# A change to a kernel

A Trainium2 kernel in raw Bass. Each change is traced through the code before it is run; then its result is given, and at the end why.

## The inputs

From the reference program:

~~~python
D_MODEL = 1024
BATCH = 1
SEQ = 1024
DEPTH = 2
CHUNK = 64
Q_BLOCK = 128
ROPE_THETA = 10000.0
NORM_EPS = 1e-6
SUBLN_EPS = 1e-5
N_A_LAYERS = DEPTH // 2
N_B_LAYERS = DEPTH - N_A_LAYERS
MLA_HEADS = D_MODEL // 128
MLA_NOPE = 128
MLA_ROPE = 64
MLA_V = 128
MLA_Q_LORA = 3 * D_MODEL // 8
MLA_KV_LORA = D_MODEL // 4
DIFF_HEADS = D_MODEL // 128
DIFF_HEAD_DIM = 64
DIFF_V_DIM = 2 * DIFF_HEAD_DIM
D_FF = 11 * D_MODEL // 4
CONV_WIDTH = 3
kernel_name = "yoco_mla_diffattn_convffn_trunk"
_drawn_inputs = setup_inputs
def setup_inputs(seed: int = 0) -> dict:
    key = jax.random.key(seed)
    ks = iter(jax.random.split(key, 32))
    def w(shape, fan_in):
        return jax.random.normal(next(ks), shape, jnp.float32) * fan_in ** -0.5
    def gain(shape):
        return 1.0 + 0.02 * jax.random.normal(next(ks), shape, jnp.float32)
    d_lat = MLA_Q_LORA + MLA_KV_LORA + MLA_ROPE
    x = jax.random.normal(next(ks), (BATCH, SEQ, D_MODEL), jnp.float32)
    return {
        "x": x,
        "g_attn_pre": gain((DEPTH, D_MODEL)),
        "g_attn_post": gain((DEPTH, D_MODEL)),
        "g_ffn_pre": gain((DEPTH, D_MODEL)),
        "g_ffn_post": gain((DEPTH, D_MODEL)),
        "mla_w_down": w((N_A_LAYERS, D_MODEL, d_lat), D_MODEL),
        "mla_g_q_lat": gain((N_A_LAYERS, MLA_Q_LORA)),
        "mla_w_uq": w((N_A_LAYERS, MLA_Q_LORA, MLA_HEADS * (MLA_NOPE + MLA_ROPE)), MLA_Q_LORA),
        "mla_g_kv_lat": gain((N_A_LAYERS, MLA_KV_LORA)),
        "mla_w_ukv": w((N_A_LAYERS, MLA_KV_LORA, MLA_HEADS * (MLA_NOPE + MLA_V)), MLA_KV_LORA),
        "mla_w_o": w((N_A_LAYERS, MLA_HEADS * MLA_V, D_MODEL), MLA_HEADS * MLA_V),
        "shared_g_kv": gain((D_MODEL,)),
        "shared_w_kv": w((D_MODEL, DIFF_HEADS * (2 * DIFF_HEAD_DIM + DIFF_V_DIM)), D_MODEL),
        "diff_w_q": w((N_B_LAYERS, D_MODEL, DIFF_HEADS * 2 * DIFF_HEAD_DIM), D_MODEL),
        "diff_lambda": 0.1 * jax.random.normal(next(ks), (N_B_LAYERS, 4, DIFF_HEAD_DIM), jnp.float32),
        "diff_g_subln": gain((N_B_LAYERS, DIFF_V_DIM)),
        "diff_w_o": w((N_B_LAYERS, DIFF_HEADS * DIFF_V_DIM, D_MODEL), DIFF_HEADS * DIFF_V_DIM),
        "ffn_w_up": w((DEPTH, D_MODEL, 2 * D_FF), D_MODEL),
        "ffn_conv_w": w((DEPTH, CONV_WIDTH, 2 * D_FF), CONV_WIDTH),
        "ffn_conv_b": 0.01 * jax.random.normal(next(ks), (DEPTH, 2 * D_FF), jnp.float32),
        "ffn_w_down": w((DEPTH, D_FF, D_MODEL), D_FF),
    }
def setup_inputs(seed=0):
    import zlib
    import numpy as np
    out = dict(_drawn_inputs(seed))
    spreads = {}
    factors = {'g_ffn_post': 3.647,
     'mla_g_q_lat': 2.969,
     'shared_g_kv': 15.326,
     'diff_g_subln': 40.328,
     'ffn_conv_b': 4.783}
    for name, (base, spread) in spreads.items():
        noise = np.random.default_rng([zlib.crc32(name.encode()), seed]).standard_normal(out[name].shape)
        drawn = base * np.exp(spread * noise) if base else spread * noise
        out[name] = __import__('jax').numpy.asarray(drawn.astype(out[name].dtype))
    for name, factor in factors.items():
        out[name] = (out[name] * factor).astype(out[name].dtype)
    return out
~~~

## The kernel

This version passes the check below. Parts that the changes do not touch are left out, as marked.

~~~python
import math
from contextlib import ExitStack
import concourse.bass as bass
from concourse import mybir
F32 = mybir.dt.float32
F32R = mybir.dt.float32r
BF16 = mybir.dt.bfloat16
ALU = mybir.AluOpType
ACT = mybir.ActivationFunctionType
AX = mybir.AxisListType
P = 128
T = 1024
D = 1024
KT = D // P
HB = 512
HEADS = D // 128
PAIRS = HEADS // 2
DFF = 11 * D // 4
HT = DFF // P
QT = 3 * D // 8 // P
KVT = D // 4 // P
LT = QT + KVT + 1
GROUPS = HT // 2
NJ = T // 256
# ... lines 25 to 43 left out
_at = 0
for _name, _n in [("attn_pre0", KT), ("attn_post0", KT), ("ffn_pre0", KT), ("ffn_post0", KT),
                  ("attn_pre1", KT), ("attn_post1", KT), ("ffn_pre1", KT), ("ffn_post1", KT),
                  ("kv", KT), ("q_lat", QT), ("kv_lat", KVT), ("subln", 1)]:
# ... lines 48 to 125 stand in the diff
            count[sort] = count.get(sort, 0) + 1
        if s[0] == "C" and s[2] != "V" and s[3] == 1 and rotated(s):
            count["W"] = count.get("W", 0) + 1
    return out, count
def rotated(s):
    return s[-1] is not None and s[0] == "C" and (s[2] == "E" or ROT["kind"] == "diff")
ROT = {"kind": "mla"}
class Body:
    def __init__(self, kind, order):
        ROT["kind"] = kind
        self.steps, self.n = numbered(order)
        self.release = {}
        for s, c in self.steps:
            if s[0] == "C":
                for u in s[4]:
                    self.release[u] = c.get("C", 0) + 1
    def get(self, k):
# ... lines 143 to 150 stand in the diff
def total(bs, k):
    return bs[0].get(k) + (PAIRS - 1) * bs[1].get(k) + bs[2].get(k)
def trunk(nc, xT, W, small, conv, lam_in, cos_in, sin_in, consts, outT):
    ctx = ExitStack()
    with ctx:
# ... lines 156 to 182 left out
        m["mla"] = dict(
            K=[at("mk0", 12, 2, F32R), at("mk1", 36, 2, F32R)],
            Q=[at("mq0", 14, 2, F32R), at("mq1", 38, 2, F32R)],
            E=at("mqe", 40, 2, F32R), V=at("mv", 22, 4, F32R, [P, 2, KT, 256]),
            PT=at("mpt", 34, 2, F32R), prob=at("mprob", 42, 4), prob1=None,
            raw=at("mraw", 46, 1), t1=at("mt1", 47, 1), sw=at("msw", 48, 1),
            cos=at("mcos", 49, 1), sin=at("msin", 50, 1), ost=at("most", 26, 2, F32R))
        m["diff"] = dict(
            K=[at("dk0", 28, 2, F32R), at("dk1", 30, 2, F32R)],
            Q=[at("dq0", 32, 2, F32R), at("dq1", 34, 2, F32R)],
            V=at("dv", 22, 4, F32R, [P, 2, KT, 256]),
            PT=at("dpt", 26, 2, F32R), prob=at("dprob", 36, 4), prob1=at("dprob1", 40, 2),
# ... lines 195 to 219 left out
        def bank(b, n=1):
            return ps[:, b * HB:(b + n) * HB]
        o_dram = nc.dram_tensor("o_dram", (HEADS, P, 2048), F32, kind="Internal").ap()
        x_dram = nc.dram_tensor("x_dram", (P, KT * T), F32, kind="Internal").ap()
        def sem(name):
            return ctx.enter_context(nc.semaphore(name))
        w_loaded = [sem("w_loaded0"), sem("w_loaded1")]
        w_gained = sem("w_gained")
        w_hi_done, w_split = sem("w_hi_done"), sem("w_split")
        consts_in, mask_in, table_in, par_in, conv_in, x_in, x_spilled, x_out, lam_loaded = (sem(n) for n in (
            "consts_in", "mask_in", "table_in", "par_in", "conv_in", "x_in", "x_spilled", "x_out", "lam_loaded"))
        consts_ready, lam_step, lam_exp = sem("consts_ready"), sem("lam_step"), sem("lam_exp")
        mask_ready, eps_set, lam_mul_done, lam_diff = (sem(n) for n in (
            "mask_ready", "eps_set", "lam_mul_done", "lam_diff"))
        proj_done, proj_out = sem("proj_done"), sem("proj_out")
        a_sq, ss_add, a_stat, a_ln, a_rstd = (sem(n) for n in ("a_sq", "ss_add", "a_stat", "a_ln", "a_rstd"))
        a_normed, x_new, x_sq, x_stat, x_ln, x_rstd = (sem(n) for n in (
            "a_normed", "x_new", "x_sq", "x_stat", "x_ln", "x_rstd"))
        h_f, h_hi, h_lo = sem("h_f"), sem("h_hi"), sem("h_lo")
        l_sq, l_stat, l_ln, l_rstd, l_norm, l_hi, l_lo, l_swap, l_rot1, l_rot2 = (sem(n) for n in (
            "l_sq", "l_stat", "l_ln", "l_rstd", "l_norm", "l_hi", "l_lo", "l_swap", "l_rot1", "l_rot2"))
        sc_done, sc_max, sc_exp, m_rec, m_one, m_done = (sem(n) for n in (
            "sc_done", "sc_max", "sc_exp", "m_rec", "m_one", "m_done"))
        t_done, t_hi, t_lo, pv_done, o_copied, o_sq, o_ln, o_rstd, o_hi, o_lo = (sem(n) for n in (
            "t_done", "t_hi", "t_lo", "pv_done", "o_copied", "o_sq", "o_ln", "o_rstd", "o_hi", "o_lo"))
        c_act, swap_in, r_sin, r_sum, r_hi, r_lo = (sem(n) for n in (
            "c_act", "swap_in", "r_sin", "r_sum", "r_hi", "r_lo"))
        o_stored, o_loaded = sem("o_stored"), sem("o_loaded")
        up_done, dn_done, tap2, tap1, conv_done, silu_done, hid_f, hid_hi, hid_lo, acc_zero, acc_done = (
            sem(n) for n in ("up_done", "dn_done", "tap2", "tap1", "conv_done", "silu_done", "hid_f",
                             "hid_hi", "hid_lo", "acc_zero", "acc_done"))
        block = ctx.enter_context(nc.Block())
        CH = {"lat": 0}
        CH["mla"] = 2 * LT
        CH["wo0"] = CH["mla"] + total(MLA_B, "C")
        CH["diff"] = CH["wo0"] + 2 * KT
        CH["wo1"] = CH["diff"] + total(DIFF_B, "C")
        KINDS = {"mla": MLA_B, "diff": DIFF_B}
        STORED = {"mla": HEADS - 2, "diff": HEADS - 1}
        X_IN = {1: 32, 2: 32, 3: 48, 4: 48}
        SQ0 = {"wo0": 1, "ffn0": 2 + 2 * KT, "wo1": 3 + 3 * KT, "ffn1": 4 + 5 * KT}
        SS = [1 + 2 * KT, 2 + 3 * KT, 3 + 5 * KT, 4 + 6 * KT]
        ASQ0 = {"wo0": 0, "ffn0": 2 * KT, "wo1": 3 * KT, "ffn1": 5 * KT}
        def slot_of(kind, name, parity):
            if kind == "mla":
                return {"E": 1}.get(name, 1 - parity)
            return {"K": 0, "Q": 1}[name]
        def unit_of(kind, prologue, s):
            name, parity = s[2], s[1]
            if kind == "mla":
                if prologue:
                    return 1 if name == "E" else 0
                return {"V": 0, "E": 3}.get(name, 1 + parity)
            if prologue:
                return 0 if name == "K" else 1
            return {"V": 0, "K": 2 + 2 * parity, "Q": 3 + 2 * parity}[name]
        def counts(kind, body, i):
            pro, mid, _ = KINDS[kind]
# ... lines 278 to 286 stand in the diff
        def gain(name, k):
            c = SMALL[name] + k
            return par[:, c:c + 1]
        def half_of(t, k, half):
            return t[:, k, half * HB:(half + 1) * HB]
        def products(pe, out, pairs, done):
            n = len(pairs)
            for i, (wh, wl, xh, xl) in enumerate(pairs):
                pe.matmul(out, wh, xh, start=i == 0, stop=False)
                pe.matmul(out, wh, xl, start=False, stop=False)
                last = pe.matmul(out, wl, xh, start=False, stop=i == n - 1)
            last.then_inc(done, 1)
# ... lines 299 to 301 left out
        def _(sp):
# ... lines 303 to 314 left out
        def _(pool):
# ... lines 316 to 333 left out
            def norm_help(n, first=False, tails=True):
# ... lines 335 to 340 left out
                def tail(i, half, k):
                    pool.wait_ge(h_hi, n * 16 + i + 1)
                    pool.tensor_tensor(half_of(h, 2 * k + 1, half), hf[:, 0, (i % 2) * HB:(i % 2 + 1) * HB],
                                       half_of(h, 2 * k, half).bitcast(F32), ALU.subtract).then_inc(h_lo, 1)
# ... lines 345 to 357 left out
            def attention(kind, before, norm=None):
                u0, ch = UNIT0[kind], CH[kind]
                pro, mid, end = KINDS[kind]
# ... lines 361 to 378 left out
                def body(i, b, n_units, skip):
                    cb = c1 + i * mid.get("C")
                    for u in range(skip, n_units):
                        if u >= 2:
                            free = (proj_done, cb + b.release[u - 2])
                        else:
                            free = (proj_done, cb - mid.get("C") + mid.release[nu - 2 + u])
# ... lines 386 to 394 left out
            def out_product(name, before):
                u0, ch = UNIT0[name], CH[name]
                for u in range(2):
                    split(u, u0 + u, before[u])
                with pool.Fori(1, KT // 2) as q:
                    free = pairs_free(ch, q - 1)
# ... lines 401 to 403 left out
            def ffn(layer, before):
# ... lines 405 to 430 left out
            with pool.Fori(1, LT // 2) as q:
                free = pairs_free(0, q - 1)
                for u in range(2):
                    split(u, 2 * q + u, free[u])
            before = attention("mla", pairs_free(0, LT // 2 - 1))
            before = out_product("wo0", before)
            before = ffn(0, before)
            pool.wait_ge(par_in, 16)
            before = attention("diff", before, norm=2)
            before = out_product("wo1", before)
            before = ffn(1, before)
            norm_help(4, tails=False)
        @block.tensor
        def _(pe):
# ... lines 445 to 456 left out
            def pair_of_units(unit, ch, first_bank_use, norm):
                for half in range(2):
                    for u in range(2):
                        if half == 0:
                            pe.wait_ge(w_split, unit + u + 1)
                        if not first_bank_use:
                            pe.wait_ge(proj_out, ch + 2 * half + u - 3)
                        todo = []
                        for k in range(KT):
                            if norm is not None:
                                wait_h(norm, half, k)
# ... lines 468 to 473 left out
                            last = pe.matmul(out, wl, xh, start=False, stop=final)
                        last.then_inc(proj_done, 1)
            def latents():
# ... lines 477 to 479 left out
                for t in range(QT + KVT):
                    for half in range(2):
                        pe.wait_ge(l_sq, t + 1)
                        pe.matmul(bank((4 if t < QT else 6) + half), ones[:, :], half_of(lat_sq, t % 2, half),
                                  start=t in (0, QT), stop=t in (QT - 1, QT + KVT - 1)).then_inc(l_stat, 1)
            def attention(kind):
                b = m[kind]
                pro, mid, end = KINDS[kind]
# ... lines 488 to 494 stand in the diff
                            o = out[:, tt * 256:(tt + 1) * 256]
                            prs = []
                            if mla:
# ... lines 498 to 508 left out
                            for i, (wh, wl, xh, xl) in enumerate(prs):
                                pe.matmul(o, wh, xh, start=i == 0, stop=False)
                                pe.matmul(o, wh, xl, start=False, stop=False)
                                last = pe.matmul(o, wl, xh, start=False, stop=i == n - 1)
                        last.then_inc(proj_done, 1)
# ... lines 514 to 516 left out
                    if mla:
                        src, k0, kn = {"K": (ckv, QT, KVT), "Q": (cq, 0, QT), "E": (cq, 0, QT)}[name]
                    else:
                        src, k0, kn = h, 0, KT
                    prs = []
                    for k in range(kn):
                        if prologue and not mla:
                            wait_h(2, part, k)
                        wh, wl = blk(slot, k0 + k)
                        prs.append((wh, wl, half_of(src, 2 * k, part), half_of(src, 2 * k + 1, part)))
                    products(pe, out, prs, proj_done)
                def steps(body, i):
                    n0 = counts(kind, body, i)
                    ch = CH[kind] - att0(kind, "C") + n0["C"]
# ... lines 531 to 537 stand in the diff
                            _, parity, j, q, comp = s
                            L = 256 * (j + 1)
                            first = j == 0 and q == 0 and comp == 0
                            t = cc["S"]
# ... lines 542 to 548 stand in the diff
                            for lo in range(0, L, HB):
                                hi_ = min(L, lo + HB)
                                kc = slice(lo, hi_)
                                out = ps[:, 2 * (t % 2) * HB + lo:2 * (t % 2) * HB + hi_]
                                Q, K = b["Q"][parity], b["K"][parity]
                                if mla:
                                    terms = [(Q[:, 0, qc], K[:, 0, kc]), (Q[:, 0, qc], K[:, 1, kc]),
                                             (Q[:, 1, qc], K[:, 0, kc])]
                                    E = b["E"]
# ... lines 558 to 566 left out
                                order = terms + rope
                                for n, (lh, rh) in enumerate(order):
                                    last = pe.matmul(out, lh, rh, start=n == 0, stop=n == len(order) - 1)
                                    if n == 0 and masked:
                                        mo = ps[:, 2 * (t % 2) * HB + L - 256:2 * (t % 2) * HB + L]
                                        pe.matmul(mo, mask_q[mrows, q * P:(q + 1) * P], mask_k[mrows, :],
                                                  start=False, stop=False)
# ... lines 574 to 584 stand in the diff
                        elif s[0] == "P":
                            _, parity, j, g = s
                            if j == 0 and parity == 0:
                                pe.wait_ge(proj_out, ch + 4)
                            pe.wait_ge(t_lo, n0["P"] + cc["P"] + 1)
                            if g == 0 and (j, parity) != (0, 0):
                                pe.wait_ge(o_lo if mla else o_copied, 2 * NJ * i + NJ * parity + j)
                            r = cc["P"] % 2
                            V = b["V"]
                            vc = slice(parity * P, (parity + 1) * P)
                            out = bank(7)[:, 0:256]
                            for e in range(2):
                                k = 2 * g + e
                                pc = slice(r * HB + e * 256, r * HB + (e + 1) * 256)
                                ph, pl = b["PT"][:, 0, pc], b["PT"][:, 1, pc]
                                pe.matmul(out, V[:, 0, k, vc], ph, start=k == 0, stop=False)
                                pe.matmul(out, V[:, 0, k, vc], pl, start=False, stop=False)
                                last = pe.matmul(out, V[:, 1, k, vc], ph, start=False, stop=k == 2 * j + 1)
# ... lines 603 to 609 stand in the diff
                steps(pro, 0)
                with pe.Fori(0, PAIRS - 1) as i:
                    steps(mid, i)
                steps(end, PAIRS - 1)
            def out_product(layer):
                name = f"wo{layer}"
                pe.wait_ge(o_loaded, 16 * (layer + 1))
                pe.wait_ge(o_lo, 2 * NJ * PAIRS * (layer + 1))
                pe.wait_ge(proj_out, CH[name])
                pair_of_units(UNIT0[name], CH[name], True, None)
                with pe.Fori(1, KT // 2) as q:
                    pair_of_units(UNIT0[name] + 2 * q, CH[name] + 4 * q, False, None)
            def ffn(layer):
                u0, up0, dn0 = UNIT0[f"ffn{layer}"], 4 * HT * layer, 8 * GROUPS * layer
                c0, h0 = 2 * HT * layer, HT * layer
                def up(n, unit, slots, wait):
                    for half in range(2):
                        for u in range(2):
# ... lines 628 to 631 left out
                            for k in range(KT):
                                wait_h(2 * layer + 1, half, k)
# ... lines 634 to 638 left out
                                last = pe.matmul(out, wl, xh, start=False, stop=k == KT - 1)
                            last.then_inc(up_done, 1)
                def down(g, par_, part, unit, slot):
                    pe.wait_ge(w_split, unit + 1)
                    pe.wait_ge(hid_lo, h0 + 2 * g + 2)
                    for f4 in range(4):
# ... lines 645 to 647 left out
                        for half in range(2):
                            out = bank(4 + 2 * (f % 2) + half)
                            for k in range(2):
# ... lines 651 to 655 left out
                                last = pe.matmul(out, wl, xh, start=False, stop=k == 1)
# ... lines 657 to 697 left out
        def _(act):
# ... lines 699 to 702 left out
            def x_norm(n, first=False, heads=True):
# ... lines 704 to 712 left out
                def head(i, half, k):
# ... lines 714 to 732 left out
            def latents():
# ... lines 734 to 745 left out
                for t in range(QT + KVT):
                    act.wait_ge(l_norm, t + 1)
                    dst = cq[:, 2 * t, :] if t < QT else ckv[:, 2 * (t - QT), :]
                    act.activation(dst, lat[:, t, :], ACT.Copy).then_inc(l_hi, 1)
                act.wait_ge(l_rot2, 1)
                act.activation(kpe[:, 0, :], lat[:, LT - 1, :], ACT.Copy).then_inc(l_hi, 1)
# ... lines 752 to 755 left out
            def attention(kind):
                b = m[kind]
                pro, mid, end = KINDS[kind]
                mla = kind == "mla"
                nth = 0 if mla else 1
                def steps(body, i, first=0, stop=None):
                    n0 = counts(kind, body, i)
                    ch = CH[kind] - att0(kind, "C") + n0["C"]
                    o0 = 2 * NJ * PAIRS * nth
# ... lines 765 to 771 stand in the diff
                            nxt = 1 - parity
                            act.wait_ge(proj_done, n + 1)
                            if name == "V":
                                act.activation(b["V"][:, 0, 2 * part:2 * part + 2, :],
                                               src.rearrange("p (t n) -> p t n", t=2), ACT.Copy).then_inc(c_act, 1)
                            elif name == "E" or not mla:
                                if part == 0:
                                    act.wait_ge(swap_in, 64 * (n0["W"] + cc["W"]))
                                act.activation(half_of(b["raw"], 0, part), src, ACT.Copy).then_inc(c_act, 1)
                                if part == 1:
                                    act.wait_ge(c_act, n0["A"] + cc["A"] + 1)
                                    act.wait_ge(r_lo, n0["R"] + cc["R"])
                                    swap(b["sw"], b["raw"], 0, swap_in)
                            else:
                                act.activation(half_of(b[name][nxt], 0, part), src, ACT.Copy,
                                               scale=MLA_SCALE if name == "Q" else 1.0).then_inc(c_act, 1)
                        elif s[0] == "R":
                            name = s[2]
                            act.wait_ge(r_sum, n0["R"] + cc["R"] + 1)
                            if name == "E":
                                act.wait_ge(sc_done, n0["S"] + cc["S"])
# ... lines 793 to 795 left out
                            act.activation(dst[:, 0, :], b["t1"][:, 0, :], ACT.Copy, scale=scale).then_inc(r_hi, 1)
                        elif s[0] == "S":
                            _, parity, j, q, comp = s
                            t, L = cc["S"], 256 * (j + 1)
                            act.wait_ge(sc_max, n0["S"] + t + 1)
                            e = (2 * j + q) % 4
                            dst = b["prob"][:, e, 0:L] if comp == 0 else b["prob1"][:, q, 0:L]
                            act.activation(dst, ps[:, 2 * (t % 2) * HB:2 * (t % 2) * HB + L], ACT.Exp,
                                           bias=nb[:, t % 8:t % 8 + 1],
                                           accum_out=sums[:, 2 * e + comp:2 * e + comp + 1]).then_inc(sc_exp, 1)
# ... lines 806 to 812 stand in the diff
                                act.wait_ge(pv_done, n0["P"] + cc["P"] + 1)
                                if mla:
                                    store_head(body, i, parity, j, bank(7)[:, 0:256], o0)
                                else:
                                    act.activation(b["o32"][:, 0, (j % 2) * 256:(j % 2) * 256 + 256],
                                                   bank(7)[:, 0:256], ACT.Copy).then_inc(o_copied, 1)
                                    act.wait_ge(o_copied, 2 * NJ * i + NJ * parity + j + 1)
# ... lines 820 to 822 left out
                        elif s[0] == "N":
# ... lines 824 to 827 left out
                            act.wait_ge(proj_out, n + 1)
                            store_head(body, i, parity, j, b["o32"][:, 0, (j % 2) * 256:(j % 2) * 256 + 256], o0)
                def store_head(body, i, parity, j, src, o0):
                    hh = 2 * i + parity
                    cols = slice(j * 256, (j + 1) * 256)
                    if body is end and (mla or parity == 1):
                        act.activation(h[:, 2 * hh, cols], src, ACT.Copy).then_inc(o_hi, 1)
                        return
                    if j == 0:
                        act.wait_ge(o_stored, 16 * (1 + hh + (STORED["mla"] if nth else 0)))
                    act.activation(b["ost"][:, 0, cols], src, ACT.Copy).then_inc(o_hi, 1)
                    if j == NJ - 1:
                        act.wait_ge(o_lo, o0 + NJ * (hh + 1))
                        act.dma_start(o_dram[bass.ds(hh, 1) if not isinstance(hh, int) else slice(hh, hh + 1), :, :]
                                      .rearrange("a p n -> p (a n)"),
                                      b["ost"][:, :, :].bitcast(F32).rearrange("p t n -> p (t n)")).then_inc(o_stored, 16)
                steps(pro, 0)
                with act.Fori(0, PAIRS - 1) as i:
# ... lines 846 to 854 stand in the diff
            def out_squares(layer):
                ch, c0 = CH[f"wo{layer}"], SQ0[f"wo{layer}"]
                def pair(q):
                    for n in range(4):
                        half, u = n // 2, n % 2
                        act.wait_ge(proj_out, ch + 4 * q + n + 1)
# ... lines 861 to 868 left out
            def ffn(layer):
                up0, c0, h0 = 4 * HT * layer, 2 * HT * layer, HT * layer
                def tile(n, tp, hp, k):
# ... lines 872 to 880 left out
                    act.activation(hid[:, 4 * hp + 2 * k, :], tg[:, 2 * tp, :], ACT.Copy).then_inc(hid_hi, 1)
                act.wait_ge(conv_in, 16 * (layer + 1))
                tile(0, 0, 0, 0)
                tile(1, 1, 0, 1)
                with act.Fori(0, (GROUPS - 1) // 2) as mm:
# ... lines 886 to 892 stand in the diff
                        act.wait_ge(ss_add, s0 + f - 1)
                    act.activation(sq[:, f % 2, :], a[:, f, :], ACT.Square).then_inc(a_sq, 1)
            act.dma_start(x[:, :, :].rearrange("p k n -> p (k n)"), xT).then_inc(x_in, 16)
            act.dma_start(par[:, :], small).then_inc(par_in, 16)
            act.dma_start(ident[:, :], consts[:, 0:128]).then_inc(consts_in, 16)
            act.dma_start(cst[:, 0, 0:512], consts[:, 128:640]).then_inc(mask_in, 16)
            act.dma_start(lam_raw[:, :], lam_in).then_inc(lam_loaded, 16)
            act.dma_start(cv[:, :], conv[0, :, :]).then_inc(conv_in, 16)
            b = m["mla"]
            act.dma_start(b["cos"][:, 0, :], cos_in).then_inc(table_in, 16)
# ... lines 903 to 908 stand in the diff
            latents()
            attention("mla")
            act.wait_ge(pv_done, total(MLA_B, "P"))
            act.wait_ge(o_lo, 2 * NJ * PAIRS)
# ... lines 913 to 927 left out
            act.wait_ge(o_lo, 2 * 2 * NJ * PAIRS)
# ... lines 929 to 935 left out
        def _(dve):
# ... lines 937 to 998 left out
            def attention(kind):
                b = m[kind]
                pro, mid, end = KINDS[kind]
                mla = kind == "mla"
                nth = 0 if mla else 1
                o0 = 2 * NJ * PAIRS * nth
                dve.wait_ge(table_in, 32 * (nth + 1))
                def tail(dst, src, hi, done, scale=1.0):
                    if scale == 1.0:
                        dve.tensor_tensor(dst, src, hi.bitcast(F32), ALU.subtract).then_inc(done, 1)
                    else:
                        dve.scalar_tensor_tensor(dst, src, scale, hi.bitcast(F32), ALU.mult, ALU.subtract
                                                 ).then_inc(done, 1)
                def store_tail(body, i, parity, j, src):
                    hh = 2 * i + parity
                    cols = slice(j * 256, (j + 1) * 256)
                    dve.wait_ge(o_hi, o0 + NJ * hh + j + 1)
                    dst = h[:, 2 * hh:2 * hh + 2, cols] if body is end and (mla or parity == 1) else b["ost"][:, :, cols]
                    tail(dst[:, 1, :], src, dst[:, 0, :], o_lo)
                def steps(body, i):
                    n0 = counts(kind, body, i)
                    ch = CH[kind] - att0(kind, "C") + n0["C"]
# ... lines 1021 to 1027 stand in the diff
                            dve.wait_ge(c_act, n0["A"] + cc["A"] + 1)
                            if name == "V":
                                v = b["V"][:, :, 2 * part:2 * part + 2, :]
                                dve.tensor_tensor(v[:, 1], src.rearrange("p (t n) -> p t n", t=2),
                                                  v[:, 0].bitcast(F32), ALU.subtract).then_inc(proj_out, 1)
                            elif name == "E" or not mla:
                                dve.wait_ge(r_lo, n0["R"] + cc["R"])
                                dve.tensor_tensor(half_of(b["t1"], 0, part), src, half_of(b["cos"], 0, part),
                                                  ALU.mult).then_inc(proj_out, 1)
# ... lines 1037 to 1040 left out
                        elif s[0] == "R":
                            name = s[2]
                            r = n0["R"] + cc["R"]
                            dve.wait_ge(swap_in, 64 * (n0["W"] + cc["W"]))
# ... lines 1045 to 1055 left out
                        elif s[0] == "S":
                            _, parity, j, q, comp = s
                            t, L = cc["S"], 256 * (j + 1)
                            dve.wait_ge(sc_done, n0["S"] + t + 1)
                            dve.tensor_reduce(nb[:, t % 8:t % 8 + 1], ps[:, 2 * (t % 2) * HB:2 * (t % 2) * HB + L],
                                              AX.X, ALU.max, negate=True).then_inc(sc_max, 1)
# ... lines 1062 to 1069 stand in the diff
                            if mla:
                                dve.tensor_scalar(b["prob"][:, e, 0:L], b["prob"][:, e, 0:L], rec[:, 2 * e:2 * e + 1], None,
                                                  ALU.mult).then_inc(m_done, 1)
                            else:
                                dve.tensor_scalar(b["prob1"][:, q, 0:L], b["prob1"][:, q, 0:L], rec[:, 2 * e + 1:2 * e + 2],
                                                  lamb[:, 0:1], ALU.mult, ALU.mult).then_inc(m_one, 1)
                                dve.wait_ge(m_one, mm - att0("diff", "M") + 1)
                                dve.scalar_tensor_tensor(b["prob"][:, e, 0:L], b["prob"][:, e, 0:L], rec[:, 2 * e:2 * e + 1],
                                                         b["prob1"][:, q, 0:L], ALU.mult, ALU.add
                                                         ).then_inc(m_done, 1)
                        elif s[0] == "T":
# ... lines 1081 to 1087 stand in the diff
                                store_tail(body, i, parity, j, bank(7)[:, 0:256])
                        elif s[0] == "N":
                            j = s[2]
                            dve.wait_ge(o_rstd, n0["N"] + cc["N"] + 1)
                            o = b["o32"][:, 0, (j % 2) * 256:(j % 2) * 256 + 256]
                            r = b["osq"][:, 0, 512 + (j % 2) * 256:512 + (j % 2) * 256 + 256]
                            dve.scalar_tensor_tensor(o, o, lamb[:, 1:2], r, ALU.mult, ALU.mult
                                                     ).then_inc(proj_out, 1)
# ... lines 1096 to 1100 left out
            def out_product(layer):
                ch, c0, q0 = CH[f"wo{layer}"], SQ0[f"wo{layer}"], ASQ0[f"wo{layer}"]
                dve.wait_ge(o_lo, 2 * NJ * PAIRS * (layer + 1))
                dve.memset(ss[:, :, :], 0.0).then_inc(ss_add, 1)
                dve.wait_ge(ss_add, c0)
                with dve.Fori(0, KT // 2) as q:
                    for n in range(4):
                        half, u = n // 2, n % 2
                        dve.wait_ge(proj_done, ch + 4 * q + n + 1)
                        dve.tensor_copy(a[:, bass.ds(2 * q + u, 1), half * HB:(half + 1) * HB]
                                        .rearrange("p a n -> p (a n)"), bank(2 * half + u)).then_inc(proj_out, 1)
# ... lines 1112 to 1115 left out
            def ffn(layer):
                c0, h0, d0 = 2 * HT * layer, HT * layer, 8 * GROUPS * layer
# ... lines 1118 to 1159 left out
                s0, q0 = SQ0[f"ffn{layer}"], ASQ0[f"ffn{layer}"]
# ... lines 1161 to 1198 left out
def kernel(**inputs):
# ... lines 1200 to 1203 left out
    get = {k: np.asarray(v) for k, v in inputs.items()}
# ... lines 1205 to 1236 left out
    def ffn(layer):
# ... lines 1238 to 1241 left out
        def part(g, half):
# ... lines 1243 to 1291 left out
    for name, v in zip(_INS, (xT, W, small, conv, lam, cos, sin, consts)):
        v = np.ascontiguousarray(v, dtype=f)
        arrays["in_" + name] = v
        args.append(nc.dram_tensor("in_" + name, v.shape, F32, kind="ExternalInput").ap())
# ... lines 1296 to 1300 left out
~~~

## The check

Each version is built for the chip and then run in the instruction-level simulator with its race detector on. The run must end, and the outputs must be finite and agree with the reference within bounds. A version can fail by a data race, a semaphore race, a deadlock, NaN or inf, wrong values, a read of memory that it has not written, or a refusal by the build. The simulator fills memory that was never written with NaN and refuses most reads of bytes that still belong to an earlier tile.

## Change 1, to the kernel above

~~~diff
--- before.py
+++ after.py
@@ -48,78 +48,110 @@
     SMALL[_name] = _at
     _at += _n
 NSMALL = _at
-def head_order(kind, parity, last):
+def pair_order(kind, last):
     comps = 1 if kind == "mla" else 2
-    v_chunks, chunks, late = [], [], []
-    if kind == "mla":
+    order, pending, norms = [], [], []
+    def fill(step):
+        order.append(step)
+        if step[0] == "S":
+            order.extend(pending)
+            pending.clear()
+            if step[4] == comps - 1:
+                pending.append(("M",) + step[1:4])
+    for parity in range(2):
+        more = not (parity == 1 and last)
+        nxt = 1 - parity
+        def scores(head, j):
+            return [("S", head, j, q, c) for q in range(2) for c in range(comps)]
+        def c(name, part, units=()):
+            return ("C", parity, name, part, units)
+        rounds = [scores(parity, 1), scores(parity, 2), scores(parity, 3), scores(nxt, 0) if more else []]
+        work = [[], [], [], []]
         if parity == 0:
-            v_chunks = [("C", "V", n, (0,) if n == 3 else ()) for n in range(4)]
-        if not (parity == 1 and last):
+            free = (0,) if kind == "mla" else (0, 1)
+            work[0] = [c("V", n, free if n == 3 else ()) for n in range(4)]
+        if more and kind == "mla":
             u = 1 + parity
-            chunks = [("C", "K", 0, ()), ("C", "K", 1, ()), ("C", "Q", 0, ()), ("C", "Q", 1, (u,))]
-        if parity == 1 and not last:
-            chunks += [("C", "E", 0, ()), ("C", "E", 1, (3,))]
-            late = [("R", "E")]
-    else:
-        if parity == 0:
-            v_chunks = [("C", "V", n, (0, 1) if n == 3 else ()) for n in range(4)]
-        if not (parity == 1 and last):
+            early = [c("K", 0), c("K", 1), c("Q", 0), c("Q", 1, (u,))]
+            if parity == 0:
+                work[1], work[2] = early[:2], early[2:]
+            else:
+                work[0], work[1] = early[:2], early[2:]
+                if not last:
+                    work[2] = [c("E", 0), c("E", 1, (3,))]
+                    work[3] = [("R", parity, "E")]
+        elif more:
             u = 2 + 2 * parity
-            chunks = [("C", "K", 0, ()), ("C", "K", 1, (u,)), ("R", "K"),
-                      ("C", "Q", 0, ()), ("C", "Q", 1, (u + 1,)), ("R", "Q")]
-    order = []
-    def take(n):
-        while chunks and n > 0:
-            c = chunks.pop(0)
-            order.append(c)
-            n -= c[0] == "C"
-    norm = []
-    for r in range(NJ + 1):
-        scores = [("S", r, q, c) for q in range(2) for c in range(comps)] if r < NJ else []
-        groups = list(range(r)) if r else []
-        steps = max(len(scores), len(groups))
-        for k in range(steps):
-            if k < len(scores):
-                s = scores[k]
-                order.append(s)
-                if s[2] == 1 and s[3] == 0:
-                    order.append(("M", r, 0))
-            if r == 0 and v_chunks:
-                for _ in range(2 if comps == 1 else 1):
-                    if v_chunks:
-                        order.append(v_chunks.pop(0))
-            if k < len(groups):
-                order.append(("T", r - 1, groups[k]))
-                take(1)
-                order.append(("P", r - 1, groups[k]))
-                if groups[k] == r - 1 and comps == 2:
-                    norm.append(r - 1)
-            elif r > 0 or parity == 1:
-                if comps == 2 and k == 2 and r < 3:
-                    take(1)
-            if norm and k >= 1 and groups and k > groups[-1]:
-                order.append(("N", norm.pop(0)))
-        if r < NJ:
-            order.append(("M", r, 1))
-        if r == NJ - 1:
-            order += late if not chunks else []
-            late = late if chunks else []
-    while norm:
-        order.append(("N", norm.pop(0)))
-    take(99)
-    order += late
-    return [(s[0], parity) + s[1:] for s in order]
+            ks = [c("K", 0), c("K", 1, (u,))]
+            qs = [("R", parity, "K"), c("Q", 0), c("Q", 1, (u + 1,))]
+            if parity == 0:
+                work[1], work[2], work[3] = ks, qs, [("R", parity, "Q")]
+            else:
+                work[0], work[1], work[2] = ks, qs, [("R", parity, "Q")]
+        before = None
+        for r in range(NJ):
+            sc, wk, fills = list(rounds[r]), list(work[r]), []
+            if r == NJ - 1:
+                fills += wk
+                wk = []
+            while sc or wk:
+                if sc:
+                    fills.append(sc.pop(0))
+                if wk:
+                    fills.append(wk.pop(0))
+            beats = r + 1
+            for g in range(r + 1):
+                part = fills[len(fills) * g // beats:len(fills) * (g + 1) // beats]
+                lead = 1 if g == 0 else 0
+                if g == 0 and part and part[0][0] == "R":
+                    lead = 2
+                for f in part[:lead]:
+                    fill(f)
+                if g == 0:
+                    order.extend(pending_of(pending, parity, r))
+                order.append(("T", parity, r, g))
+                for f in part[lead:]:
+                    fill(f)
+                if before is not None:
+                    order.append(before)
+                    if norms:
+                        order.append(norms.pop(0))
+                    if comps == 2 and before[2] == before[3]:
+                        norms.append(("N",) + before[1:3])
+                before = ("P", parity, r, g)
+        order.append(before)
+        if comps == 2:
+            norms.append(("N",) + before[1:3])
+    order.extend(pending)
+    order.extend(norms)
+    return order
+def pending_of(pending, parity, j):
+    due = [m_ for m_ in pending if m_[1:3] == (parity, j)]
+    for m_ in due:
+        pending.remove(m_)
+    return due
 def prologue_order(kind):
     if kind == "mla":
-        return [("C", 1, "K", 0, ()), ("C", 1, "K", 1, ()), ("C", 1, "Q", 0, ()), ("C", 1, "Q", 1, (0,)),
-                ("C", 1, "E", 0, ()), ("C", 1, "E", 1, (1,)), ("R", 1, "E")]
-    return [("C", 1, "K", 0, ()), ("C", 1, "K", 1, (0,)), ("R", 1, "K"),
-            ("C", 1, "Q", 0, ()), ("C", 1, "Q", 1, (1,)), ("R", 1, "Q")]
+        steps = [("C", 1, "K", 0, ()), ("C", 1, "K", 1, ()), ("C", 1, "Q", 0, ()), ("C", 1, "Q", 1, (0,)),
+                 ("C", 1, "E", 0, ()), ("C", 1, "E", 1, (1,)), ("R", 1, "E")]
+        return steps + [("S", 0, 0, 0, 0), ("S", 0, 0, 1, 0), ("M", 0, 0, 0), ("M", 0, 0, 1)]
+    steps = [("C", 1, "K", 0, ()), ("C", 1, "K", 1, (0,)), ("R", 1, "K"),
+             ("C", 1, "Q", 0, ()), ("C", 1, "Q", 1, (1,)), ("R", 1, "Q")]
+    return steps + [("S", 0, 0, 0, 0), ("S", 0, 0, 0, 1), ("S", 0, 0, 1, 0), ("M", 0, 0, 0),
+                    ("S", 0, 0, 1, 1), ("M", 0, 0, 1)]
 def numbered(order):
-    count, out = {}, []
+    count, out, scores, norms = {}, [], {}, {}
     for s in order:
         k = "C" if s[0] == "N" else s[0]
-        out.append((s, dict(count)))
+        c = dict(count)
+        if s[0] == "S":
+            scores[s[1:4]] = c.get("S", 0) + 1
+        elif s[0] == "M":
+            c["need"] = scores[s[1:4]]
+            norms[s[1:4]] = c.get("M", 0) + 1
+        elif s[0] == "T":
+            c["need"] = norms.get((s[1], s[2], 1), 0)
+        out.append((s, c))
         count[k] = count.get(k, 0) + 1
         sort = "N" if s[0] == "N" else "A" if s[0] == "C" else None
         if sort:
@@ -143,8 +175,8 @@
         return self.n.get(k, 0)
 def bodies(kind):
     pro = Body(kind, prologue_order(kind))
-    mid = Body(kind, head_order(kind, 0, False) + head_order(kind, 1, False))
-    end = Body(kind, head_order(kind, 0, True) + head_order(kind, 1, True))
+    mid = Body(kind, pair_order(kind, False))
+    end = Body(kind, pair_order(kind, True))
     return pro, mid, end
 MLA_B = bodies("mla")
 DIFF_B = bodies("diff")
@@ -278,9 +310,7 @@
             if body is pro:
                 return {k: att0(kind, k) for k in "SMTPRCNWA"}
             return {k: att0(kind, k) + pro.get(k) + i * mid.get(k) for k in "SMTPRCNWA"}
-        def chunk_bank(kind, body, c):
-            pro = KINDS[kind][0]
-            return bank(4 + ((0 if body is pro else pro.get("C")) + c) % 2)
+        CHUNK_BANK = 4
         def att0(kind, k):
             return 0 if kind == "mla" else total(MLA_B, k)
         NORM_TILES = [(half, k) for half in range(2) for k in range(KT)]
@@ -488,7 +518,7 @@
                 mla = kind == "mla"
                 def chunk(s, out, prologue, ch, unit):
                     _, parity, name, part, _ = s
-                    pe.wait_ge(proj_out, ch - 1)
+                    pe.wait_ge(proj_out, ch)
                     if name == "V":
                         for tt in range(2):
                             tok = slice((2 * part + tt) * P, (2 * part + tt + 1) * P)
@@ -531,7 +561,7 @@
                     un = UNIT0[kind] + (0 if body is pro else 2 + i * (4 if mla else 6))
                     for s, c in body.steps:
                         cc = {k: c.get(k, 0) for k in "SMTPRCNWA"}
-                        out_bank = chunk_bank(kind, body, cc["C"])
+                        out_bank = bank(CHUNK_BANK)
                         if s[0] == "C":
                             chunk(s, out_bank, body is pro, ch + cc["C"], un + unit_of(kind, body is pro, s))
                         elif s[0] == "S":
@@ -542,7 +572,7 @@
                             if first:
                                 pe.wait_ge(proj_out, ch + cc["C"])
                                 pe.wait_ge(r_lo, n0["R"] + cc["R"])
-                            if not (j == 0 and q * (1 if mla else 2) + comp < 2):
+                            if not (body is pro and mla):
                                 pe.wait_ge(sc_exp, n0["S"] + t - 1)
                             rows = slice(64 * (parity if mla else comp), 64 * (parity if mla else comp) + 64)
                             qc = slice(j * 256 + q * P, j * 256 + (q + 1) * P)
@@ -574,11 +604,11 @@
                             last.then_inc(sc_done, 1)
                         elif s[0] == "T":
                             _, parity, j, g = s
-                            pe.wait_ge(m_done, n0["M"] + 8 * parity + 2 * (j + 1))
+                            pe.wait_ge(m_done, n0["M"] + c["need"])
                             for e in range(2):
                                 for q in range(2):
                                     k = 2 * g + e
-                                    last = pe.transpose(bank(6)[:, (2 * e + q) * P:(2 * e + q + 1) * P],
+                                    last = pe.transpose(bank(5 + cc["T"] % 2)[:, (2 * e + q) * P:(2 * e + q + 1) * P],
                                                         b["prob"][:, (2 * j + q) % 4, k * P:(k + 1) * P],
                                                         ident[:, :])
                             last.then_inc(t_done, 1)
@@ -603,7 +633,7 @@
                             last.then_inc(pv_done, 1)
                         elif s[0] == "N":
                             pe.wait_ge(o_sq, n0["N"] + cc["N"] + 1)
-                            pe.wait_ge(proj_out, ch + cc["C"] - 1)
+                            pe.wait_ge(proj_out, ch + cc["C"])
                             jj = s[2]
                             pe.matmul(out_bank[:, 0:256], ones[:, :], b["osq"][:, 0, (jj % 2) * 256:(jj % 2) * 256 + 256],
                                       start=True, stop=True).then_inc(proj_done, 1)
@@ -765,7 +795,7 @@
                     for s, c in body.steps[first:stop]:
                         cc = {k: c.get(k, 0) for k in "SMTPRCNWA"}
                         n = ch + cc["C"]
-                        src = chunk_bank(kind, body, cc["C"])
+                        src = bank(CHUNK_BANK)
                         parity = s[1]
                         if s[0] == "C":
                             name, part = s[2], s[3]
@@ -806,7 +836,7 @@
                         elif s[0] == "T":
                             r = cc["T"] % 2
                             act.wait_ge(t_done, n0["T"] + cc["T"] + 1)
-                            act.activation(b["PT"][:, 0, r * HB:(r + 1) * HB], bank(6), ACT.Copy).then_inc(t_hi, 1)
+                            act.activation(b["PT"][:, 0, r * HB:(r + 1) * HB], bank(5 + r), ACT.Copy).then_inc(t_hi, 1)
                         elif s[0] == "P":
                             _, parity, j, g = s
                             if g == j:
@@ -846,9 +876,10 @@
                     steps(mid, i)
                 ne = STORED[kind]
                 cut = next(k for k, (s, c) in enumerate(end.steps) if s[:3] == ("M", 1, 1))
+                scores_by_then = counts(kind, end, PAIRS - 1)["S"] + end.steps[cut][1]["S"]
                 steps(end, PAIRS - 1, 0, cut)
                 act.wait_ge(o_stored, 16 * (1 + ne + (STORED["mla"] if nth else 0)))
-                act.wait_ge(sc_done, att0(kind, "S") + (PAIRS - 1) * mid.get("S") + end.get("S") // 2 + 1)
+                act.wait_ge(sc_done, scores_by_then)
                 act.dma_start(h[:, 0:2 * ne, :].bitcast(F32).rearrange("p (a t) n -> p a (t n)", t=2),
                               o_dram[0:ne, :, :].rearrange("a p n -> p a n")).then_inc(o_loaded, 16)
                 steps(end, PAIRS - 1, cut, len(end.steps))
@@ -886,7 +917,8 @@
                     for g in range(2):
                         for k in range(2):
                             tile(4 * mm + 2 + 2 * g + k, k, 1 - g, k)
-                d0, s0, q0 = 8 * GROUPS * (layer + 1) - 8, SQ0[f"ffn{layer}"], 0
+                d0, s0 = 8 * GROUPS * (layer + 1) - 8, SQ0[f"ffn{layer}"]
+                act.preload_act_table_set("natural_log_exp_and_others")
                 for f in range(KT):
                     act.wait_ge(acc_done, d0 + f + 1)
                     if f >= 2:
@@ -903,6 +935,7 @@
             act.dma_start(b["sin"][:, 0, :], sin_in).then_inc(table_in, 16)
             act.nop().then_inc(o_stored, 16)
             act.wait_ge(eps_set, 2)
+            act.preload_act_table_set("natural_log_exp_and_others")
             act.wait_ge(lam_step, 2)
             act.activation(lamb[:, 2:4], lamb[:, 0:2], ACT.Exp).then_inc(lam_exp, 1)
             x_norm(0, first=True)
@@ -1021,7 +1054,7 @@
                     for s, c in body.steps:
                         cc = {k: c.get(k, 0) for k in "SMTPRCNWA"}
                         n = ch + cc["C"]
-                        src = chunk_bank(kind, body, cc["C"])
+                        src = bank(CHUNK_BANK)
                         parity = s[1]
                         if s[0] == "C":
                             name, part = s[2], s[3]
@@ -1062,8 +1095,7 @@
                         elif s[0] == "M":
                             _, parity, j, q = s
                             e, L, mm = (2 * j + q) % 4, 256 * (j + 1), n0["M"] + cc["M"]
-                            per = NJ * 2 * (1 if mla else 2)
-                            dve.wait_ge(sc_exp, n0["S"] + per * parity + (2 * j + q + 1) * (1 if mla else 2))
+                            dve.wait_ge(sc_exp, n0["S"] + c["need"])
                             w = 1 if mla else 2
                             dve.reciprocal(rec[:, 2 * e:2 * e + w], sums[:, 2 * e:2 * e + w]).then_inc(m_rec, 1)
                             dve.wait_ge(m_rec, mm + 1)
@@ -1081,7 +1113,7 @@
                             r = cc["T"] % 2
                             dve.wait_ge(t_hi, n0["T"] + cc["T"] + 1)
                             rc = slice(r * HB, (r + 1) * HB)
-                            tail(b["PT"][:, 1, rc], bank(6), b["PT"][:, 0, rc], t_lo)
+                            tail(b["PT"][:, 1, rc], bank(5 + r), b["PT"][:, 0, rc], t_lo)
                         elif s[0] == "P" and mla:
                             _, parity, j, g = s
                             if g == j:
~~~

### Trace

1. Hunks in order.
- `pair_order` replaces `head_order`: the step order of S, M, C, T, P, N, R for a pair of heads. Scores for round 0 of the next head move into the previous round or body, and P trails T by one.
- `prologue_order` gains the round-0 S and M steps.
- `numbered` adds `c["need"]` for M and T.
- `bodies` calls the new function.
- Chunks and N use only bank 4. `chunk` waits for `ch` and N for `ch + cc["C"]`, not one less.
- The PE's `sc_exp` wait is skipped only in the MLA prologue.
- T waits `m_done` by `need` and alternates banks 5 and 6. ACT and DVE read `bank(5 + r)`.
- ACT takes its `sc_done` bound for the `o_dram` reload from `cut`. Two `preload_act_table_set` calls are added.
- DVE's M waits `sc_exp` by `need`.

2. Counts. MLA S steps: prologue 2, mid 16, end 14. With `PAIRS` = 4 that gives 2+48+14 = 64, the eight heads times eight. Diff is 4, 32 and 28, so 128. M steps are 2+48+14 = 64 for each kind. `CH` uses C counts. A diff pair has 8 N steps: each of the four rounds of two parities appends one, and `order.extend(norms)` ends the body. The totals agree.

3. Does an S overwrite its score banks too early? Body lengths are all even, so `t % 2` alternates across bodies. Mid t=0 in MLA waits `sc_exp` ≥ 2+0-1 = 1, which is prologue S0, the previous user of banks 0 and 1. Mid t=1 waits for 2. In the MLA prologue the first S waits `proj_out` for all 2*LT projections plus the chunks, so banks 0 to 3 are drained. `nb[:, t % 8]` restarts at 0 after only two prologue steps. The reuse distance is then 2, which those same `sc_exp` waits cover. Closed.

4. Can T read prob before M? `pending_of` flushes the M steps of (parity, r) before T(r,0). `need` is the count after M(.,.,1). For T(0,0,0) in a body `need` is 0, and `n0["M"]` already includes the M steps of round 0 that the previous body or the prologue holds. M's `need` is the S count including its last comp. Closed.

5. Prob slots `(2*j+q) % 4`: S(r+1) reuses the slots of r-1. It stands after T(r-1, r-1) in PE order, and matmuls complete in program order by the Trainium skill's TensorE page. ACT's exp waits `sc_max`, which follows `sc_done`. For the next head's round 0, issued in round 3, slots 0 and 1 belong to round 2, which is finished. Closed.

6. T banks 5 and 6: T(n+1) reuses the bank of T(n-1). Before T(n+1) the PE issues P(n-1), which waits `t_lo` for that T, and DVE's tail is the last reader of the bank. A body has 20 T steps, an even number, and its last P is appended before the next body. `PT` slot r is rewritten only after `t_done` of T(n+1), which lies after P(n-1). Closed.

7. Bank 4 single use: each chunk waits for every earlier `proj_out`. For a C step DVE increments that after waiting for ACT's `c_act`, and for an N step after waiting for ACT's `o_rstd`, so the bank's readers are finished. V chunks are the first four C steps, so P's `ch + 4` is right. Q and K of the next head precede its first S. In round 3 `fills += wk` puts R before the scores, and ACT's R for E waits for `sc_done` of all earlier scores. Closed.

8. Where do the N steps of diff go? `norms` is popped only inside `if before is not None:`. In parity 0, P(3,3) is appended after the round loop, and then `norms.append(("N",) + before[1:3])` queues N(0,3). Parity 1 sets `before = None`. In its round 0 the only T therefore pops nothing. Round 1 at g=0 appends P(1,0,0) and then pops N(0,3). So N(0,3) now stands inside head 1, after its first P.
Is `o32` slot 1 safe? P(1,1,1) follows T(1,1,1), which stands after N(0,3), and `t_lo` orders it on DVE. That part closes.

9. ACT in the end body of diff: `cut = next(... s[:3] == ("M", 1, 1))`. Parity 1 round 0 has `work[0]` empty and fills S(1,1,0,0), S(1,1,0,1), S(1,1,1,0), S(1,1,1,1). The first is issued as lead, then T(1,0,0), then S(1,1,0,1), then S(1,1,1,0), after which `fill` extends `pending` with M(1,1,0). The cut falls there, in round 0. The question is whether N(0,3), issued in round 1, lies before the cut. It does not.

10. What does ACT wait for at the cut? `act.wait_ge(o_stored, 16 * (1 + ne + STORED["mla"]))` with `ne = STORED["diff"]` = 7 and `STORED["mla"]` = 6 asks for 16*14 = 224. The increments before it are the `nop` 1, MLA heads 0 to 5 for 6, and diff heads 0 to 5 in the three mid bodies for 6. That makes 13, or 208. The fourteenth is head 6, parity 0 of the end body. `body is end and (mla or parity == 1)` is false for it, so it goes through `ost`. Its `dma_start(... ).then_inc(o_stored, 16)` is issued by ACT under `if j == NJ - 1`, in the N step of (0,3). That step is in `steps(end, PAIRS - 1, cut, len(end.steps))`, after the wait in ACT's own stream. ACT cannot reach it, and the printed ACT lines show no other path to that store.

11. Does MLA meet the same? There the store sits in P with g == j, and `ne` = 6 covers heads stored in the mid bodies. 1+6 = 7 increments exist before the end body, so its wait passes. `scores_by_then` counts 8+2 = 10 end scores, all issued by the PE without the reload. It passes.

12. Remaining places. `preload_act_table_set` writes no named tensor and only names a set holding exp and ln. Whether the builder accepts it cannot be settled from the printed lines, though nothing argues against it. The new `q0` removal leaves only `s0` used in the printed lines.

13. Weighing. Banks, `PT`, prob, `nb` and the counting waits close. The fault in steps 8 to 10 holds on every schedule: ACT waits for 224 on `o_stored` while the only missing 16 comes from its own later DMA. The other engines then starve behind ACT. The forecast is a hang in the last pair of the diff attention.

Verdict before the run: it deadlocks (chance of passing: 3 in 100).

### Result

The version deadlocked.

~~~text
DeadlockException: Deadlock detected!
simulate(): machine quiescent with 41 timeline(s) still parked — deadlock:
  core 0 I-10986: parked on SemWait { wait: SyncWait { sync_type: semaphore, id: 169, ant_name: Some("o_stored"), wait_mode: sem_ge_imm, wait_value: Some(224), wait_reg: None }, receive_overhead_ns: 4 }
  core 0 I-13417: parked on SemWait { wait: SyncWait { sync_type: semaphore, id: 149, ant_name: Some("sc_exp"), wait_mode: sem_ge_imm, wait_value: Some(184), wait_reg: None }, receive_overhead_ns: 7 }
  core 0 I-14000: parked on SemWait { wait: SyncWait { sync_type: semaphore, id: 104, ant_name: Some("w_split"), wait_mode: sem_ge_reg, wait_value: None, wait_reg: Some("SP_tmp_125") }, receive_overhead_ns: 0 }
[cut]
~~~

## Trying a fix

Step 10 found it: the message's `o_stored` wait for 224 stands at ACT's cut, before head 6's store in N(0,3). The `sc_exp` 184 is DVE's M(1,1,1), starved behind it; the list is cut. The cut must follow N(0,3).

~~~diff
--- before.py
+++ after.py
@@ -876,5 +876,5 @@
                     steps(mid, i)
                 ne = STORED[kind]
-                cut = next(k for k, (s, c) in enumerate(end.steps) if s[:3] == ("M", 1, 1))
+                cut = next(k for k, (s, c) in enumerate(end.steps) if s[:3] == ("M", 1, 2))
                 scores_by_then = counts(kind, end, PAIRS - 1)["S"] + end.steps[cut][1]["S"]
                 steps(end, PAIRS - 1, 0, cut)
~~~

In diff, M(1,2,0) follows S(1,2,1,0), which stands after P(1,0,0) and N(0,3), so the fourteenth store precedes the wait. `scores_by_then` grows to 23 end scores for diff and 12 for MLA. Each rests only on steps before the cut, and all reads of `h` by chunks still come earlier. The later reload delays no printed wait inside attention. The remaining risk is a second fault in the last head or the second FFN, which the hang hid. Chance of passing: 86 in 100.

The patched version passed the check.

The run confirms that the moved cut clears the hang and that no second fault followed in the simulator; the version was not run on a chip. The patch cures the fault. It also moves the reload later in ACT's order in MLA, where the cut was sound. The forecast's "the fourteenth store" is false: it is the thirteenth store and the fourteenth increment, since the first comes from the `nop`.

## Why change 1 failed

An engine runs its own stream in order, so a wait cannot be met by an increment that the same engine issues after it. The Trainium skill's page on the architecture's big picture gives each engine one instruction stream with one program counter, and head 6's store stands behind the wait in ACT's. Before the change, `while norm:` flushed N(0,3) at the end of head 0, ahead of the cut. The Trainium skill's page on debugging hangs lists unsatisfiable waits as a cause, so a chip would hang too.

The trace in hindsight. The forecast was right. Steps 8 to 10 decided it, and their numbers recount correctly. Step 11's MLA contrast also holds: 7 increments, and 10 end scores by the cut of the failing version.

Step 12 is false where it says "leaves only `s0` used in the printed lines": `d0` is used as well, in `act.wait_ge(acc_done, d0 + f + 1)`. Step 9 is worded wrongly where `fill` "extends `pending` with M(1,1,0)": M(1,1,0) was already in `pending` after S(1,1,0,1), and after S(1,1,1,0) `order.extend(pending)` moves it into `order`; the place of the cut is right. Step 12's open doubt about `preload_act_table_set` is settled in the simulator: the program was built with both calls, and the patched version ran to its end and passed.

To carry over. When a change reorders steps in a list that one engine runs in two parts around a wait, find each increment that the wait's count needs and that this engine itself issues, and check that it lies before the cut in the new order, for every kind that shares the code. An increment from another engine may come later, as long as it does not depend on work that stands behind the wait.
